# A change to a kernel

A Trainium2 kernel in raw Bass. Each change is traced through the code before it is run; then its result is given, and at the end why.

## The inputs

From the reference program:

~~~python
D_MODEL = 1024
BATCH = 1
SEQ = 1024
DEPTH = 1
DEC_BATCH = 8
DEC_SEQ = 8
PAST_LEN = 1024
PAGE_SIZE = 128
HEAD_DIM = 64
HEADS_PER_GROUP = 4
GROUPS = ((128, 1), (512, 4), (2048, 16))
N_GROUPS = 3
N_ATT_HEADS = N_GROUPS * HEADS_PER_GROUP
ATT_W = N_ATT_HEADS * HEAD_DIM
ATT_OUT_W = HEADS_PER_GROUP * HEAD_DIM
CONV_W = D_MODEL // 2
CONV_K = 3
D_FF = 4 * D_MODEL
N_BUCKETS = 32
MAX_DISTANCE = 2048
BLOCK = 128
EPS = 1e-6
SCALE = HEAD_DIM ** -0.5
SPLITS = (ATT_W, ATT_W, ATT_W, CONV_W, CONV_W, CONV_W, D_MODEL, D_MODEL)
PROJ_W = 3 * ATT_W + 3 * CONV_W + 2 * D_MODEL
kernel_name = "hybrid_dilated_attn_gated_conv_step"
_drawn_inputs = setup_inputs
def setup_inputs(seed: int = 0) -> dict:
    key = jax.random.key(seed)
    ks = jax.random.split(key, 20)
    f32 = jnp.float32
    n = lambda k, shape, s: jax.random.normal(k, shape, f32) * s
    wb = [min(win, PAST_LEN) for win, _ in GROUPS]
    return {
        "x_prompt": n(ks[0], (BATCH, SEQ, D_MODEL), 1.0),
        "x_sample": n(ks[1], (DEC_BATCH, DEC_SEQ, D_MODEL), 1.0),
        "cache_kv_g0": n(ks[2], (DEPTH, DEC_BATCH, wb[0], 2, HEADS_PER_GROUP, HEAD_DIM), 1.0),
        "cache_kv_g1": n(ks[3], (DEPTH, DEC_BATCH, wb[1], 2, HEADS_PER_GROUP, HEAD_DIM), 1.0),
        "cache_kv_g2": n(ks[4], (DEPTH, DEC_BATCH, wb[2], 2, HEADS_PER_GROUP, HEAD_DIM), 1.0),
        "state_conv": n(ks[5], (DEPTH, DEC_BATCH, CONV_K - 1, CONV_W), 1.0),
        "w_in": n(ks[6], (DEPTH, D_MODEL, PROJ_W), D_MODEL ** -0.5),
        "w_att_out": n(ks[7], (DEPTH, ATT_OUT_W, D_MODEL), ATT_OUT_W ** -0.5),
        "w_conv_out": n(ks[8], (DEPTH, CONV_W, D_MODEL), CONV_W ** -0.5),
        "w_o": n(ks[9], (DEPTH, D_MODEL, D_MODEL), D_MODEL ** -0.5),
        "conv_w": n(ks[10], (DEPTH, CONV_K, CONV_W), CONV_K ** -0.5),
        "conv_b": n(ks[11], (DEPTH, CONV_W), 0.02),
        "rel_bias": n(ks[12], (N_BUCKETS, N_ATT_HEADS), 0.5),
        "norm_mix": 1.0 + n(ks[13], (DEPTH, D_MODEL), 0.05),
        "norm_mlp": 1.0 + n(ks[14], (DEPTH, D_MODEL), 0.05),
        "w_ff1": n(ks[15], (DEPTH, D_MODEL, D_FF), D_MODEL ** -0.5),
        "w_ff2": n(ks[16], (DEPTH, D_FF, D_MODEL), D_FF ** -0.5),
        "norm_final": 1.0 + n(ks[17], (D_MODEL,), 0.05),
    }
def setup_inputs(seed=0):
    import zlib
    import numpy as np
    out = dict(_drawn_inputs(seed))
    spreads = {}
    factors = {'conv_b': 5.296}
    for name, (base, spread) in spreads.items():
        noise = np.random.default_rng([zlib.crc32(name.encode()), seed]).standard_normal(out[name].shape)
        drawn = base * np.exp(spread * noise) if base else spread * noise
        out[name] = __import__('jax').numpy.asarray(drawn.astype(out[name].dtype))
    for name, factor in factors.items():
        out[name] = (out[name] * factor).astype(out[name].dtype)
    return out
~~~

## The kernel

This version passes the check below. Parts that the changes do not touch are left out, as marked.

~~~python
from contextlib import ExitStack
import numpy as np
import concourse.bass as bass
from concourse import mybir
F32 = mybir.dt.float32
F32R = mybir.dt.float32r
ACT = mybir.ActivationFunctionType
ALU = mybir.AluOpType
AX_X = mybir.AxisListType.X
ds = bass.ds
P = 128
D = 1024
KD = D // P
SEQ = 1024
NB_S, T_S = 8, 8
SAMP = NB_S * T_S
TOK = SEQ + SAMP
TILES = 9
GROUPS = ((128, 1), (512, 4), (2048, 16))
NG, NH, HD = 3, 4, 64
ATT_W = NG * NH * HD
GW = NH * HD
CONV_W = 512
FC = CONV_W // P
D_FF = 4096
N_BUCKETS, MAX_DISTANCE = 32, 2048
EPS = 1e-6
SCALE = HD ** -0.5
NEG = -1e30
# ... lines 30 to 35 stand in the diff
S_QKV, S_PROMPT, S_SAMPLE, S_GATE, S_MIX, S_OUT, S_MLP, S_END = 0, 18, 30, 46, 54, 62, 70, 134
def bucket(dist):
    n = np.asarray(dist)
    exact = N_BUCKETS // 2
    large = exact + (np.log(np.maximum(n, 1) / exact) / np.log(MAX_DISTANCE / exact)
                     * (N_BUCKETS - exact)).astype(np.int32)
    return np.where(n < exact, n, np.minimum(large, N_BUCKETS - 1))
def bias_selector():
    sel = np.zeros((N_BUCKETS + 1, NG, TABLE), np.float32)
    for g, (win, dil) in enumerate(GROUPS):
        for w in range(TABLE):
            rel = DIAG0 - w
            if 0 <= rel <= win // dil:
                sel[bucket(rel * dil), g, w] = 1.0
            else:
                sel[N_BUCKETS, g, w] = NEG
    return sel.reshape(N_BUCKETS + 1, NG * TABLE)
# ... lines 53 to 64 left out
class Step:
    def __init__(self, c, *terms):
        self.c, self.terms, self.p = c, terms, c % 2
        self.s, self.before = c, c // 2
        for factor, reg in terms:
            self.s = reg * factor + self.s
            self.before = reg * (factor // 2) + self.before
    def __add__(self, n):
        return Step(self.c + n, *self.terms)
def flat(ap):
    return ap.rearrange("p o t -> p (o t)")
def above_zero(value):
# ... lines 77 to 83 stand in the diff
def build(nc, x_p, x_s, ckv, state, w_in, w_att, w_conv, w_o, conv_w, conv_b, rel_bias, g_mix,
          g_mlp, w_ff1, w_ff2, g_fin, selector, identity, y_p, y_s, kvp, conv_p, kvs, conv_s):
    es = ExitStack()
    base = 16640
    at = lambda name, shape, off, dt=F32: nc.alloc_sbuf_tensor_at(name, list(shape), dt, offset=base + off)
    RA, RB, RC, RW, RD = 0, 69632, 139264, 174080, 198656
    xhi = at("xhi", [P, KD, TOK], RA, F32R)
    xlo = at("xlo", [P, KD, TOK], RA + 34816, F32R)
    mhi = at("mhi", [P, KD, TOK], RA, F32R)
    mlo = at("mlo", [P, KD, TOK], RA + 34816, F32R)
# ... lines 94 to 98 left out
    onehot = at("onehot", [N_BUCKETS + 1, NG * TABLE], RC)
    btab = at("btab", [12, NG * TABLE], RC + 4608)
    relb = at("relb", [N_BUCKETS + 1, 12], RC + 9216)
    rows = at("rows", [20, CONV_W], RC + 9280)
    grow = at("grow", [KD, P], RC + 11328)
    toe2 = at("toe2", [P, NH, P], RC + 11840)
    bhi = at("bhi", [P, FC, TOK], RC, F32R)
    blo = at("blo", [P, FC, TOK], RC + 17408, F32R)
    x2 = at("x2", [P, KD, TOK], RC)
    ident = at("ident", [P, P], RD)
    cT = at("cT", [P, FC * 20], RD + 512)
    g2c = at("g2c", [P, KD], RD + 832)
# ... lines 111 to 114 left out
    us = at("us", [P, NB_S, T_S + 2], RD + 2400)
    csb = at("csb", [P, FC, 18], RD + 2720)
    bias_s = at("bias_s", [32, 1176], RD + 3008)
    cst = at("cst", [18, CONV_W], RD + 7712)
    cO = at("cO", [P, 2, NG, P], RD + 7712)
    cC = at("cC", [P, 2, NG, P], RD + 10784)
# ... lines 121 to 125 left out
    xt = at("xt", [P, TILES, D], RB)
# ... lines 127 to 129 left out
    tm = [at(f"tm{p}", [P, TILES, P], RB + 53760 + 4608 * p) for p in range(2)]
# ... lines 131 to 137 left out
    U = at("U", [P, FC, TOK], RB + 47104)
    z = at("z", [P, TOK], RB + 64512)
    kvc = at("kvc", [P, TILES, 2 * GW], RB)
    kTs = at("kTs", [P, 2, TILES * P], RB + 18432)
# ... lines 142 to 145 left out
    kst = at("kst", [P, 6, T_S], RB + 34432)
    vn = at("vn", [NG * T_S, GW], RB + 34624)
# ... lines 148 to 154 left out
    xp = [at(f"xp{p}", [P, TILES, P], RB + 8192 + 4608 * p) for p in range(2)]
# ... lines 156 to 168 left out
    bank = [es.enter_context(nc.psum_tensor(f"bank{i}", [P, 512], F32)) for i in range(8)]
    scratch = lambda name, shape: nc.dram_tensor(name, shape, F32, kind="Internal").ap()
    d_T = scratch("d_T", [3, ATT_W, TOK])
    d_tm = scratch("d_tm", [2, NG, TILES, P, GW])
    d_bt = scratch("d_bt", [12, NG, TABLE])
    d_skew = scratch("d_skew", [12, P * TABLE])
    d_toe2 = scratch("d_toe2", [NH, P, P])
    d_O = scratch("d_O", [NG * NH, HD, SEQ])
    d_st = scratch("d_st", [NG * NH, 16, P])
    d_c = scratch("d_c", [NG, NH, 8, P])
    d_m = scratch("d_m", [KD, P, TOK])
    def sem(name):
        return es.enter_context(nc.semaphore(name))
# ... lines 182 to 188 stand in the diff
    x_sq, rs_d, rs_a = sem("x_squares"), sem("rstd_by_dve"), sem("rstd_root")
    x_scaled, x_pe, x_hi, x_lo = sem("x_scaled"), sem("x_turned"), sem("x_hi"), sem("x_lo")
    stg_a = sem("stage_prompt_tail")
    stg_st = [sem("stage_stored0"), sem("stage_stored1")]
    tm_pe, tm_a, tm_d = sem("token_major_turned"), sem("token_major_by_act"), sem("token_major_by_dve")
    tm_st = [sem("token_major_stored0"), sem("token_major_stored1")]
    u_in = [sem("unit_in0"), sem("unit_in1")]
    s_pe, s_d, s_a = sem("scores"), sem("scores_biased"), sem("scores_exp")
    pt_pe, pt_a, pt_d = sem("probs_turned"), sem("probs_by_act"), sem("probs_by_dve")
    pv_pe, o_a, o_d = sem("values"), sem("out_by_act"), sem("out_by_dve")
    o_st = [sem("out_stored0"), sem("out_stored1")]
    cs_d, cs_pe, cs_ev, cs_st = sem("state_gathered"), sem("state_turned"), sem("state_copied"), sem("state_stored")
    z_a, z_d, b_hi, b_lo = sem("z_first_term"), sem("z_terms"), sem("b_hi"), sem("b_lo")
    cf_in, cf_d, cf_a, cf_st = sem("stats_in"), sem("coef_by_dve"), sem("coef_exp"), sem("coef_stored")
    q_zero, k_in, q_in, v_in = sem("q_zeroed"), sem("sample_keys_in"), sem("sample_queries_in"), sem("sample_values_in")
    kt_pe, kt_a, kt_d = sem("keys_turned"), sem("keys_by_act"), sem("keys_by_dve")
    xq_pe, xq_d, xq_a, rl_d = sem("sample_scores"), sem("sample_biased"), sem("sample_exp"), sem("sample_sums")
    sv_pe, sn_d, so_pe, ats_a = sem("sample_values"), sem("sample_normed"), sem("sample_out_turned"), sem("sample_out")
    mb_d, m_st = sem("gated_convolution"), sem("gates_stored")
    cm_in, cm_d, at_hi, at_lo = sem("combine_in"), sem("combined"), sem("att_hi"), sem("att_lo")
    res_in, mix_in = [sem("residual_in0"), sem("residual_in1")], [sem(f"mix_in{j}") for j in range(KD)]
    res_pe, res_d = sem("residual_turned"), sem("residual_copied")
    mt_p, m_hi, m_lo = sem("mixed"), sem("m_hi"), sem("m_lo")
    sq_a, sqa_p, h_hi, h_lo = sem("x2_squares"), sem("squares_added"), sem("h_hi"), sem("h_lo")
    ones_p, n2_pe, r2_d = sem("ones_set"), sem("norm2_sum"), sem("norm2")
    f_rel, f_hi, f_lo, y_d = sem("relu"), sem("f_hi"), sem("f_lo"), sem("mlp_added")
    gf_in, one_p, yT_d, sqf_a, ssf_p = sem("g_final_in"), sem("one_set"), sem("y_weighted"), sem("y_squares"), sem("y_squares_added")
    yn_pe, yn_d, yr_a = sem("y_norms"), sem("y_rstd"), sem("y_root")
    yt_pe, yt_a, yt_d = sem("y_turned"), sem("y_normed_by_act"), sem("y_normed_by_dve")
    y_st = [sem(f"y_stored{i}") for i in range(3)]
# ... lines 219 to 256 left out
    def _(sp):
        def weights(src, nk, st_):
            if above_zero(st_.s - 1):
                sp.wait_ge(w_lo, st_.s - 1)
            sp.dma_start(wr[st_.p][:, 0:nk, :], src).then_inc(w_raw[st_.p], 16)
        for t in range(TILES):
            if t < 8:
                sp.dma_start(xt[:, t, :], x_p[0, t * P:(t + 1) * P, :]).then_inc(x_in[t], 16)
            else:
                sp.dma_start(xt[0:SAMP, 8, :], xs_dram).then_inc(x_in[t], 16)
            if t in (2, 5):
# ... lines 268 to 311 stand in the diff
            for k in range(6):
                weights(W_IN[:, :, ds(i * ATT_W + (ATT_W + k * P), P)], KD, Step(6 + k, (6, i)))
        def unit_weights(g, i, p):
            weights(W_IN[:, :, ds(i * (2 * P) + (prompt_col[g] + p * P), P)], KD, Step(S_PROMPT + 4 * g + p, (2, i)))
        for p in range(2):
            sp.wait_ge(stg_st[p], 16 * 4)
            sp.wait_ge(tm_st[p], tm_total(p) + 16 * TM_STORES[0])
        sp.wait_ge(toe_st, 16 * 13)
        def unit(g, i, p):
            h = i * 2 + p
# ... lines 322 to 324 left out
            sp.dma_start(qT[p][:], d_T[0, rows_, 0:SEQ]).then_inc(u_in[p], 16)
            sp.dma_start(kT[p][:], d_T[1, rows_, 0:SEQ]).then_inc(u_in[p], 16)
            sp.dma_start(vU[p][:], d_tm[1, g, 0:8, :, ds(i * (2 * HD) + p * HD, HD)].rearrange("i p e -> p i e")).then_inc(u_in[p], 16)
            if g == 2:
                sp.dma_start(bU[p][:, P:2 * P], d_toe2[ds(h, 1)].rearrange("h p c -> (h p) c")).then_inc(u_in[p], 16)
            else:
                skewed = d_skew[ds(i * 2 + (NH * g + p), 1), P - 1:P - 1 + (TABLE - 1) * P]
                sp.dma_start(bU[p][:], skewed.rearrange("h (p c) -> (h p) c", c=TABLE - 1)[:, 0:2 * P]).then_inc(u_in[p], 16)
# ... lines 333 to 347 left out
        def conv_weights(b):
            weights(W_CONV[:, :, ds(b * P, P)], FC, Step(S_SAMPLE, (2, b)))
# ... lines 350 to 357 left out
        def query_loads(b):
            for h in range(NH):
                half = 64 * (h % 2)
                sp.dma_start(qbd[half:half + 64, h // 2::2, h * T_S:(h + 1) * T_S],
                             d_T[0].rearrange("(g h e) t -> h e g t", g=NG, h=NH)[h, :, :, ds(b * T_S + SEQ, T_S)]).then_inc(q_in, 16)
            sp.dma_start(kst[:], d_T[1].rearrange("(j p) t -> p j t", p=P)[:, :, ds(b * T_S + SEQ, T_S)]).then_inc(q_in, 16)
        def value_loads(b):
# ... lines 365 to 369 left out
            for g in range(NG):
                sp.dma_start(vn[g * T_S:(g + 1) * T_S, :], d_tm[1, g, 8, ds(b * T_S, T_S), :]).then_inc(v_in, 16)
        def combine_loads(n):
            for hp in range(2):
                sp.dma_start(cO[:, hp, :, :],
                             d_O.rearrange("(g q h) e t -> q (h e) g t", g=NG, q=2)[hp, :, :, ds(n * P, P)]).then_inc(cm_in, 16)
                for h2 in range(2):
                    sp.dma_start(cC[64 * h2:64 * h2 + 64, hp, :, :],
                                 bass.AP(d_c.tensor, n * P + (2 * hp + h2) * SEQ, [[0, 64], [NH * SEQ, NG], [1, P]])).then_inc(cm_in, 16)
# ... lines 379 to 389 left out
        for k in range(2):
            for g in range(NG):
                stats = lambda h: ((g * NH + h) * 16 + 8 * k) * P
                dil = GROUPS[g][1]
                run = P // dil
                if g == 0:
                    sp.dma_start(cf[:, 3 * k, :], bass.AP(d_st.tensor, stats(0), [[16 * P, NH], [P, 8], [1, P]])).then_inc(cf_in, 16)
                else:
                    for h in range(NH):
                        sp.dma_start(cf[8 * h:8 * h + 8, 3 * k + g, :],
                                     bass.AP(d_st.tensor, stats(h), [[run, 8], [SEQ // dil, dil], [1, run]])).then_inc(cf_in, 16)
        sp.wait_ge(cs_st, 32)
        def sequence_loads(b):
# ... lines 403 to 410 left out
            if isinstance(b, int):
                sp.wait_ge(cf_d, 14)
                for g in range(NG):
                    sp.dma_start(d_c[g].rearrange("h t c -> (h t) c"), cf[:, 13 + g, :]).then_inc(cf_st, 16)
                sp.wait_ge(cf_st, 48)
            else:
                wait_apart(sp, tab_in, (cm_d, b * 3 - 3))
# ... lines 418 to 457 left out
        with nc.allow_non_contiguous_dma(reason="one column per 128 features"):
# ... lines 459 to 467 left out
        for t in range(TILES):
# ... lines 469 to 477 left out
    def _(pe):
# ... lines 479 to 491 left out
                last = pe.matmul(bank[c][:, 0:n], wl[st_.p][:, k, :], a, start=False, stop=(k == nk - 1))
            if k1 in (None, nk):
                last.then_inc(ready, 1)
        def late(st_, hi, lo, split, ks):
            def tile(k):
                if k == 0:
                    pe.wait_ge(split, ks[0])
                if k in ks:
                    pe.wait_ge(split, k + 1)
            for c in range(3):
# ... lines 502 to 523 stand in the diff
                    last = pe.transpose(bank[3 + n % 4][:, k * P:k * P + w],
                                        xt[0:w, t, (4 * half + k) * P:(4 * half + k + 1) * P], ident[0:w, 0:w])
                last.then_inc(x_pe, 1)
        def turn(kv, k, grp):
            if grp == 0:
# ... lines 529 to 545 stand in the diff
        with pe.Fori(0, 2) as i:
            for k in range(6):
                for c in range(3):
                    chunk(Step(6 + k, (6, i)), KD, c, xhi, xlo)
                    if k:
                        turn(i * 6 + (k - 1), k - 1, c)
            for c in range(3):
                turn(i * 6 + 5, 5, c)
        def scores(g, i, p, j):
            if j == 0:
# ... lines 556 to 567 left out
        def turn_probs(g, i, p, j):
# ... lines 569 to 571 left out
            for n in (2 * j, 2 * j + 1):
                c0 = (n % 2) * 256
                if blocks(g)[n]:
                    pe.transpose(out[:, c0:c0 + P], pS[:, n, 0:P], ident[:])
                last = pe.transpose(out[:, c0 + P:c0 + 256], pS[:, n, P:2 * P], ident[:])
# ... lines 577 to 587 left out
        def turn_stats(g, i, p):
            ring_free(g, i, p, 4)
            pe.transpose(bank[6 + (5 * p + 4) % 2][0:16, 0:P], st[p][:], ident[:]).then_inc(pt_pe, 1)
        pe.wait_ge(tm_d, 24)
        pe.wait_ge(tm_a, 12)
        for g in range(NG):
            if g == 2:
                pe.wait_ge(cs_d, 2)
                pe.wait_ge(s_d, 64)
                for f in range(FC):
                    last = pe.transpose(bank[3][0:18, f * P:(f + 1) * P], csb[:, f, :], ident[:])
# ... lines 599 to 619 left out
        def turn_keys(b, j):
# ... lines 621 to 623 left out
            for n, (hp, tile) in enumerate(KEYS[j]):
                last = pe.transpose(bank[6 + j % 2][:, n * P:(n + 1) * P], kvc[:, tile, hp * P:(hp + 1) * P], ident[:])
            last.then_inc(kt_pe, 1)
        def sample_scores(b):
# ... lines 628 to 635 left out
            for g in range(NG):
# ... lines 637 to 644 left out
        def turn_sample_probs(b):
            wait_apart(pe, tab_in, (kt_d, b * 4 + 2))
            pe.wait_ge(xq_a, b * 3 + 3)
            for n, c0 in enumerate([0] + [152 + P * m for m in range(8)]):
                pe.transpose(bank[7][:, 32 * n:32 * n + 32], xs[:, c0:c0 + P], ident[0:32, 0:32])
            pe.transpose(bank[7][0:24, 288:320], xs[:, P:P + 24], ident[0:32, 0:32]).then_inc(kt_pe, 1)
        def sample_values(b):
            pe.wait_ge(v_in, b * 112 + 112)
            wait_apart(pe, tab_in, (kt_d, b * 4 + 4))
            pe.matmul(bank[3][0:32, 0:GW], pTs[0:24, 288:320], vn[:], start=True, stop=False)
            for n in range(TILES):
                last = pe.matmul(bank[3][0:32, 0:GW], pTs[:, 32 * n:32 * n + 32], kvc[:, n, GW:2 * GW],
                                 start=False, stop=(n == TILES - 1))
            last.then_inc(sv_pe, 1)
        def turn_sample_out(b):
            wait_apart(pe, tab_in, (sn_d, b + 1))
            for hp in range(2):
                last = pe.transpose(bank[4][:, 32 * hp:32 * hp + 32], osn[:, hp * P:(hp + 1) * P], ident[0:32, 0:32])
            last.then_inc(so_pe, 1)
        def sample(b):
            st0 = Step(S_SAMPLE, (2, b))
            if isinstance(b, int):
                for c in range(3):
                    chunk(st0, FC, c, bhi, blo)
                for j in range(5):
                    turn_keys(b, j)
            else:
                turn_keys(b, 0)
                turn_keys(b, 1)
                chunk(st0, FC, 0, bhi, blo)
# ... lines 675 to 677 left out
                chunk(st0, FC, 1, bhi, blo)
                turn_keys(b, 4)
                chunk(st0, FC, 2, bhi, blo)
# ... lines 681 to 694 left out
        with pe.Fori(0, 4) as i:
            for p in range(2):
# ... lines 697 to 701 left out
                for t in range(TILES):
                    w = rows_of(t)
                    last = pe.transpose(bank[3 + t // 4][:, (t % 4) * P:(t % 4) * P + w], xp[p][0:w, t, :], ident[0:w, 0:w])
# ... lines 705 to 752 left out
        for t in range(TILES):
            w = rows_of(t)
            pe.wait_ge(yT_d, 3 * KD - 3 + sum((t * P + w) > t0 for t0, _ in CH))
            for half in range(2):
# ... lines 757 to 759 left out
                for k in range(4):
                    last = pe.transpose(bank[n % 6][0:w, k * P:(k + 1) * P], yT[:, 4 * half + k, t * P:t * P + w], ident[:])
                last.then_inc(yt_pe, 1)
            if t == 2:
# ... lines 764 to 766 left out
                for v in range(TILES):
                    cut = slice(v * P, v * P + rows_of(v))
                    pe.matmul(bank[6][0:rows_of(v), v:v + 1], ssf[:, cut], one[:], start=True, stop=False)
                    last = pe.matmul(bank[6][0:rows_of(v), v:v + 1], sqf[1][:, cut], one[:], start=False, stop=True)
                last.then_inc(yn_pe, 1)
    @block.scalar
    def _(act):
        def split_hi(st_, nk):
            act.wait_ge(w_raw[st_.p], st_.before * 16 + 16)
            if above_zero(st_.s * 3 - 3):
                act.wait_ge(ready, st_.s * 3 - 3)
# ... lines 778 to 789 stand in the diff
            act.wait_ge(x_in[t], 16)
            if t:
                act.wait_ge(x_sq, t)
            act.activation(junk[0:w, :], xt[0:w, t, :], ACT.Square, accum_out=ssq[0:w, t:t + 1]).then_inc(x_sq, 1)
        def root_x(n):
            act.wait_ge(rs_d, 5 * n + 1)
            act.activation(rst[:, 1, 3 * n:3 * n + 3], rst[:, 0, 3 * n:3 * n + 3], ACT.Sqrt).then_inc(rs_a, 1)
        def split_x_hi(t):
            w = rows_of(t)
            for half in range(2):
                n = 2 * t + half
                act.wait_ge(x_pe, n + 1)
                act.activation(xhi[:, 4 * half:4 * half + 4, t * P:t * P + w],
                               bank[3 + n % 4][:].rearrange("p (k t) -> p k t", k=4)[:, :, 0:w], ACT.Copy).then_inc(x_hi, 1)
# ... lines 804 to 816 left out
        def token_major(kv, i, k):
            act.wait_ge(tm_pe, kv * 3 + 2)
            act.wait_ge(tm_st[k % 2], tm_before(k, i))
            act.activation(tm[k % 2][:, 4:8, :], bank[4][:].rearrange("p (i c) -> p i c", i=4), ACT.Copy).then_inc(tm_a, 1)
        def token_major_store(kv, i, k):
# ... lines 822 to 827 left out
            def part(out):
                return out.rearrange("l b n k h e -> (l b n) k (h e)")[:, ds(i, 1), cols].rearrange("n k c -> n (k c)")
            act.dma_start(part(kvs[g]), tm[p][0:SAMP, 8, :]).then_inc(tm_st[p], 16)
            out = part(kvp[g])
# ... lines 832 to 839 left out
        def qkv_step(st_, d_part, k, kv, i):
            p, g = k % 2, k // 2
            split_hi(st_ + 1, KD)
            if above_zero(st_.before * 16):
                act.wait_ge(stg_st[p], st_.before * 16)
            if kv is not None:
                act.wait_ge(tm_pe, i * 18 + 3 * max(k - 1, 0))
            chunk_in(st_, 0)
            act.activation(*stage_chunk(p, g, 0), ACT.Copy).then_inc(taken[0], 1)
            if kv is not None and k:
                token_major(kv - 1, i, k - 1)
            chunk_in(st_, 2)
            act.activation(*stage_chunk(p, g, 2), ACT.Copy).then_inc(stg_a, 1)
            act.activation(stg[p][:, SEQ:TOK], bank[2][:, SEQ - CH[2][0]:CH[2][1]], ACT.Copy).then_inc(taken[2], 1)
            act.wait_ge(stg_a, st_.s + 1)
            for c in range(3):
                act.wait_ge(taken[c], st_.s + 1)
# ... lines 857 to 863 stand in the diff
                qkv_step(Step(6 + k, (6, i)), d_T[ds(i + 1, 1)].rearrange("o f t -> (o f) t"), k, i * 6 + k, i)
            token_major(i * 6 + 5, i, 5)
            token_major_store(i * 6 + 5, i, 5)
        def exps(g, i, p, j):
            for n in (2 * j, 2 * j + 1):
                lo = 0 if blocks(g)[n] else P
                act.wait_ge(s_d, i * 16 + (32 * g + 8 * p + n + 1))
                act.activation(pS[:, n, lo:2 * P], pS[:, n, lo:2 * P], ACT.Exp, bias=st[p][:, n:n + 1], scale=-1.0,
                               accum_out=st[p][:, 8 + n:9 + n]).then_inc(s_a, 1)
        def prompt_chunk(g, st_, f, c):
            t0, n = CH[c]
            if g == 0 and c != 1:
# ... lines 876 to 879 left out
                act.activation(col(U, f, FC, t0, t0 + n), bank[c][:, 0:n], ACT.Copy).then_inc(taken[c], 1)
            if g == 2:
                act.wait_ge(taken[c], st_.s + 1)
                act.activation(col(bhi, f, FC, t0, t0 + n), z[:, t0:t0 + n], ACT.Copy).then_inc(b_hi, 1)
        def probs_act(g, i, p, j):
# ... lines 885 to 887 left out
            act.activation(*probs_copy(g, j, bank[6 + (5 * p + j) % 2]), ACT.Copy).then_inc(pt_a, 1)
        for g in range(NG):
            if g == 2:
                act.wait_ge(toe_st, 16 * 13)
# ... lines 892 to 894 left out
            with act.Fori(0, 2) as i:
                for p in range(2):
                    st_ = Step(S_PROMPT + 4 * g + p, (2, i))
                    f, u = i * 2 + p, i * 2 + (4 * g + p)
                    if g == 2:
                        act.wait_ge(b_lo, f * 3)
                        cz = f * 20
                        act.activation(z[:], col(U, f, FC, 0, TOK), ACT.Identity, scale=cT[:, ds(cz + 18, 1)],
                                       bias=cT[:, ds(cz + 19, 1)]).then_inc(z_a, 1)
# ... lines 904 to 918 left out
                    act.activation(*out_copy(g, p, 1), ACT.Copy).then_inc(o_a, 1)
                    act.wait_ge(pt_pe, i * 10 + (20 * g + 5 * p + 5))
                    act.activation(stT[p][:], bank[6 + (5 * p + 4) % 2][0:16, 0:P], ACT.Copy).then_inc(pt_a, 1)
# ... lines 922 to 926 left out
        def keys_act(b, j):
            act.wait_ge(kt_pe, b * 6 + (j + 1))
            if j < 4:
                c0 = P + 512 * (j % 2)
                act.activation(kTs[:, j // 2, c0:c0 + 512], bank[6][:], ACT.Copy).then_inc(kt_a, 1)
            else:
                act.activation(kTs[:, :, 0:P], bank[6][:, 0:256].rearrange("p (k c) -> p k c", k=2), ACT.Copy).then_inc(kt_a, 1)
        def coefficients_act():
            for g in range(NG):
                act.wait_ge(cf_d, 3 + g)
                act.activation(cf[:, 7 + g, :], cf[:, 7 + g, :], ACT.Exp).then_inc(cf_a, 1)
        def combined_hi(n):
            act.wait_ge(cf_st, 48)
            act.wait_ge(cm_d, n * 3 + 3)
            act.activation(athi[:, :, ds(n * P, P)], cS[:], ACT.Copy).then_inc(at_hi, 1)
        def sample_out(b):
            act.wait_ge(so_pe, b + 1)
            for h in range(NH):
                half, hp = 64 * (h % 2), h // 2
                act.activation(ats[half:half + 64, hp, ds(b * T_S, T_S)],
                               bank[4][half:half + 64, 32 * hp + 8 * h:32 * hp + 8 * h + 8], ACT.Copy).then_inc(ats_a, 1)
        def sample(b):
# ... lines 949 to 954 left out
            act.activation(bb[:, 0:352], bank[0][:, 0:352], ACT.Copy).then_inc(taken[0], 1)
# ... lines 956 to 960 left out
            act.activation(bb[:, 720:TOK], bank[2][:, 0:368], ACT.Copy).then_inc(taken[2], 1)
            split_hi(st0 + 2, KD)
            act.wait_ge(xq_d, b * 4 + 4)
            for k, (c0, w) in enumerate(((0, 152), (152, 512), (664, 512))):
                act.activation(xs[:, c0:c0 + w], xs[:, c0:c0 + w], ACT.Exp, bias=sm[:, 3:4], scale=-1.0,
# ... lines 966 to 983 left out
        def gate_act(i, p):
            j, st_ = i * 2 + p, Step(S_GATE + p, (2, i))
            split_hi(st_ + 1, KD)
            if isinstance(i, int) and p == 0:
# ... lines 988 to 990 left out
                act.activation(athi[:, :, SEQ:TOK], ats[:], ACT.Copy).then_inc(at_hi, 1)
# ... lines 992 to 1002 left out
        def m_split_hi(j, p):
            act.wait_ge(mt_p, j + 1)
            act.activation(col(mhi, j, KD, 0, TOK), mt[p][:], ACT.Copy).then_inc(m_hi, 1)
# ... lines 1006 to 1013 left out
        with act.Fori(0, 4) as i:
            for p in range(2):
# ... lines 1016 to 1019 left out
                act.activation(col(hhi, j, KD, 0, TOK), col(x2, j, KD, 0, TOK), ACT.Copy, scale=g2c[:, ds(j, 1)]).then_inc(h_hi, 1)
                wait_apart(act, tab_in, (sqa_p, j))
                act.activation(sq2[:], col(x2, j, KD, 0, TOK), ACT.Square).then_inc(sq_a, 1)
        def up_act(q, i, p):
            st_ = Step(S_MLP + p, (16, q), (2, i))
            split_hi(st_ + 1, KD)
            for c, (t0, n) in enumerate(CH):
# ... lines 1027 to 1032 left out
                act.activation(col(fhi, i * 2 + p, KD, t0, t0 + n), r[:, 0:n], ACT.Copy).then_inc(f_hi, 1)
# ... lines 1034 to 1045 left out
        def squares(i, p):
# ... lines 1047 to 1052 left out
            else:
                wait_apart(act, tab_in, (y_d, i * 6 + 3 * (3 * KD + p + 1)), (ssf_p, j - 1))
# ... lines 1055 to 1066 left out
        act.activation(rst[:, 1, 0:TILES], rst[:, 0, 0:TILES], ACT.Sqrt).then_inc(yr_a, 1)
        act.wait_ge(yn_d, 6)
        for t in range(TILES):
# ... lines 1070 to 1073 left out
            act.activation(yt[t % 3][0:w, 0:512], bank[(2 * t) % 6][0:w, :], ACT.Copy,
                           scale=rst[0:w, 4, t:t + 1]).then_inc(yt_a, 1)
    @block.vector
    def _(dve):
# ... lines 1078 to 1082 left out
        def chunk_in(st_, c):
            dve.wait_ge(ready, st_.s * 3 + (c + 1))
        def rstd(sem_d, base, sem_a, roots, sl):
            v, root, r, t, y = (rst[sl[0], k, sl[1]] for k in (0, 1, 4, 2, 3))
            dve.wait_ge(sem_a, roots)
            dve.reciprocal(r, root).then_inc(sem_d, 1)
            dve.wait_ge(sem_d, base + 1)
            dve.scalar_tensor_tensor(t, r, 1.0, r, ALU.mult, ALU.mult).then_inc(sem_d, 1)
            dve.wait_ge(sem_d, base + 2)
            dve.scalar_tensor_tensor(y, t, -0.5, v, ALU.mult, ALU.mult).then_inc(sem_d, 1)
# ... lines 1093 to 1101 stand in the diff
            dve.tensor_scalar(rst[:, 0, cut], ssq[:, cut], 1.0 / D, EPS, ALU.mult, ALU.add).then_inc(rs_d, 1)
            rstd(rs_d, 5 * n + 1, rs_a, n + 1, (slice(None), cut))
        def scale_x(t):
            w = rows_of(t)
            dve.scalar_tensor_tensor(xt[0:w, t, :], xt[0:w, t, :], rst[0:w, 4, t:t + 1], gb[0:w, :],
                                     ALU.mult, ALU.mult).then_inc(x_scaled, 1)
        def split_x_lo(t):
            w = rows_of(t)
            for half in range(2):
                n = 2 * t + half
                cut = (slice(None), slice(4 * half, 4 * half + 4), slice(t * P, t * P + w))
                dve.wait_ge(x_hi, n + 1)
                dve.tensor_tensor(xlo[cut], bank[3 + n % 4][:].rearrange("p (k t) -> p k t", k=4)[:, :, 0:w],
                                  f32(xhi[cut]), ALU.subtract).then_inc(x_lo, 1)
        rstd_x(0)
        dve.wait_ge(gb_in, 16)
# ... lines 1118 to 1138 left out
        def qkv_step(st_, k, kv, i):
            p, g = k % 2, k // 2
            split_lo(st_ + 1, KD)
            if kv is not None and k:
                token_major(kv - 1, i, k - 1, 0)
            if above_zero(st_.before * 16):
                dve.wait_ge(stg_st[p], st_.before * 16)
            if kv is not None:
                dve.wait_ge(tm_pe, i * 18 + 3 * max(k - 1, 0))
            chunk_in(st_, 1)
# ... lines 1149 to 1155 stand in the diff
                qkv_step(Step(6 + k, (6, i)), k, i * 6 + k, i)
            token_major(i * 6 + 5, i, 5, 0)
            token_major(i * 6 + 5, i, 5, 2)
        def bias_scores(g, i, p, j):
            if j == 0:
                dve.wait_ge(u_in[p], i * 64 + 64 * (2 * g + 1))
                dve.wait_ge(pt_pe, i * 10 + (20 * g + 5 * p))
            wait_apart(dve, tab_in, (s_pe, i * 8 + (16 * g + 4 * p + j + 1)))
            for n in (2 * j, 2 * j + 1):
                lo = 0 if blocks(g)[n] else P
                c0 = (n % 2) * 256
                dve.tensor_tensor_reduce(pS[:, n, lo:2 * P], bank[3 + j % 2][:, c0 + lo:c0 + 256], bU[p][:, lo:2 * P],
                                         -SCALE, HUGE, ALU.add, ALU.min, st[p][:, n:n + 1]).then_inc(s_d, 1)
        def z_terms(f, i):
            w = lambda k: cT[:, ds(f * 20 + (16 + k), 1)]
            last = lambda n: dve.wait_ge(z_d, f * 6 + n)
            dve.tensor_copy(us[:, :, 0:2], cT[:, ds(f * 20, 16)].rearrange("p (b k) -> p b k", k=2)).then_inc(z_d, 1)
            dve.tensor_copy(us[:, :, 2:2 + T_S], col(U, f, FC, SEQ, TOK).rearrange("p (b t) -> p b t", t=T_S)).then_inc(z_d, 1)
            zs = z[:, SEQ:TOK].rearrange("p (b t) -> p b t", t=T_S)
            dve.wait_ge(z_a, f + 1)
            for k in (1, 0):
                last(2 if k else 4)
                dve.scalar_tensor_tensor(z[:, 2 - k:SEQ], col(U, f, FC, 0, SEQ - 2 + k), w(k), z[:, 2 - k:SEQ],
                                         ALU.mult, ALU.add).then_inc(z_d, 1)
                dve.scalar_tensor_tensor(zs, us[:, :, k:k + T_S], w(k), zs, ALU.mult, ALU.add).then_inc(z_d, 1)
            last(6)
        def prompt_chunk(g, st_, f, c):
            t0, n = CH[c]
            if g == 0 and c == 1:
# ... lines 1185 to 1188 left out
                dve.tensor_copy(col(U, f, FC, t0, t0 + n), bank[c][:, 0:n]).then_inc(taken[c], 1)
            if g == 1:
                chunk_in(st_, c)
                u = col(U, f, FC, t0, t0 + n)
                dve.tensor_tensor(u, bank[c][:, 0:n], u, ALU.mult).then_inc(taken[c], 1)
            if g == 2:
# ... lines 1195 to 1197 left out
                dve.tensor_tensor(col(blo, f, FC, t0, t0 + n), z[:, t0:t0 + n], f32(col(bhi, f, FC, t0, t0 + n)),
# ... lines 1199 to 1203 left out
        for g in range(NG):
# ... lines 1205 to 1207 left out
            if g == 2:
                dve.tensor_copy(csb[:, :, 0:2], U[:, :, SEQ - 2:SEQ]).then_inc(cs_d, 1)
                dve.tensor_copy(csb[:, :, 2:18].rearrange("p f (b k) -> p f b k", k=2),
                                U[:, :, SEQ:TOK].rearrange("p f (b t) -> p f b t", t=T_S)[:, :, :, T_S - 2:T_S]).then_inc(cs_d, 1)
# ... lines 1212 to 1242 left out
        def coefficient_exponents():
# ... lines 1244 to 1248 left out
            for g in range(NG):
                dve.tensor_tensor(like(T(7 + g), g), like(T(6), g), by_token(T(g), g), ALU.subtract).then_inc(cf_d, 1)
        def coefficients():
            for g in range(NG):
# ... lines 1253 to 1261 left out
            for g in range(NG):
# ... lines 1263 to 1282 left out
        def sample(b):
# ... lines 1284 to 1291 left out
            wait_apart(dve, tab_in, (xq_pe, b + 1), (kt_pe, b * 6))
            for k, (c0, w, src) in enumerate(((0, 152, 3), (152, 512, 4), (664, 512, 5))):
                dve.tensor_tensor_reduce(xs[:, c0:c0 + w], bank[src][0:32, 0:w], bias_s[:, c0:c0 + w],
                                         -SCALE, HUGE, ALU.add, ALU.min, sm[:, k:k + 1]).then_inc(xq_d, 1)
# ... lines 1296 to 1323 left out
        dve.wait_ge(sb_in, 16 * 33)
# ... lines 1325 to 1364 left out
        with dve.Fori(0, 4) as i:
            for p in range(2):
# ... lines 1367 to 1373 left out
                dve.scalar_tensor_tensor(col(hlo, j, KD, 0, TOK), col(x2, j, KD, 0, TOK), g2c[:, ds(j, 1)],
# ... lines 1375 to 1436 left out
        rstd(yn_d, 2, yr_a, 1, (slice(None), slice(0, TILES)))
        for t in range(TILES):
            w = rows_of(t)
            dve.wait_ge(yt_pe, 2 * t + 2)
            if t >= 3:
                dve.wait_ge(y_st[t % 3], 16 * (t // 3))
            dve.tensor_scalar(yt[t % 3][0:w, 512:D], bank[(2 * t + 1) % 6][0:w, :], rst[0:w, 4, t:t + 1], None,
                              ALU.mult).then_inc(yt_d, 1)
    @block.gpsimd
    def _(pool):
        pool.memset(relb[N_BUCKETS:N_BUCKETS + 1, :], 1.0).then_inc(relb_one, 1)
        pool.wait_ge(relb_one, 1)
        pool.memset(ssq[:], 1.0).then_inc(ssq_one, 1)
        pool.wait_ge(ssq_one, 1)
# ... lines 1451 to 1456 stand in the diff
        pool.wait_ge(q_zero, 1)
        for j in range(KD):
            for c in range(3):
                pool.wait_ge(taken[c], S_MIX + 1 + j)
            pool.wait_ge(mix_in[j], 16)
            pool.tensor_tensor(mt[j % 2][:], mt[j % 2][:], ml[j][:], ALU.add).then_inc(mt_p, 1)
            pool.wait_ge(mt_p, j + 1)
        pool.wait_ge(at_lo, 9)
        pool.wait_ge(q_zero, 1)
        pool.memset(ones[:], 1.0).then_inc(ones_p, 1)
# ... lines 1467 to 1480 left out
_INS = ["x_prompt", "x_sample", "cache_kv_g0", "cache_kv_g1", "cache_kv_g2", "state_conv", "w_in", "w_att_out",
        "w_conv_out", "w_o", "conv_w", "conv_b", "rel_bias", "norm_mix", "norm_mlp", "w_ff1", "w_ff2", "norm_final"]
_OUTS = [(1, SEQ, D), (NB_S, T_S, D), (1, 1, 128, 2, 4, 64), (1, 1, 512, 2, 4, 64), (1, 1, 1024, 2, 4, 64),
         (1, 1, 2, CONV_W), (1, NB_S, T_S, 2, 4, 64), (1, NB_S, T_S, 2, 4, 64), (1, NB_S, T_S, 2, 4, 64),
         (1, NB_S, 2, CONV_W)]
def kernel(**inputs):
# ... lines 1487 to 1493 left out
    given["selector"] = bias_selector()
    given["identity"] = _np.eye(P, dtype=_np.float32)
# ... lines 1496 to 1499 left out
    build(nc, args["x_prompt"], args["x_sample"], [args[f"cache_kv_g{g}"] for g in range(NG)], args["state_conv"],
          args["w_in"][0], args["w_att_out"][0], args["w_conv_out"][0], args["w_o"][0], args["conv_w"], args["conv_b"],
          args["rel_bias"], args["norm_mix"], args["norm_mlp"], args["w_ff1"][0], args["w_ff2"][0], args["norm_final"],
          args["selector"], args["identity"], o[0], o[1], o[2:5], o[5], o[6:9], o[9])
    r = _run(nc, [arrays], core_ids=[0])
    return tuple(r.results[0][f"out_{i}_dram"] for i in range(len(_OUTS)))
~~~

## The check

Each version is built for the chip and then run in the instruction-level simulator with its race detector on. The run must end, and the outputs must be finite and agree with the reference within bounds. A version can fail by a data race, a semaphore race, a deadlock, NaN or inf, wrong values, a read of memory that it has not written, or a refusal by the build. The simulator fills memory that was never written with NaN and refuses most reads of bytes that still belong to an earlier tile.

## Change 1, to the kernel above

~~~diff
--- before.py
+++ after.py
@@ -30,6 +30,7 @@
 HUGE = 3e38
 CH = ((0, 352), (352, 368), (720, 368))
 TABLE = 384
+WARM = (36, 2)
 DIAG0 = 255
 COL_Q, COL_B, COL_C, COL_H, COL_GA, COL_GB = 0, 2304, 2816, 3328, 3840, 4864
 PROJ_W = 5888
@@ -77,7 +78,7 @@
     return not isinstance(value, int) or value > 0
 def wait_apart(eng, tab_in, *waits):
     values = [v if isinstance(v, int) else eng.compute_val(v) for _, v in waits]
-    eng.wait_ge(tab_in, 16 * 7)
+    eng.wait_ge(tab_in, 16 * 6)
     for (sem, _), value in zip(waits, values):
         if above_zero(value):
             eng.wait_ge(sem, value)
@@ -182,7 +183,7 @@
     w_raw = [sem("weights_in0"), sem("weights_in1")]
     w_hi, w_lo, ready = sem("weights_hi"), sem("weights_lo"), sem("chunk_ready")
     taken = [sem(f"chunk{c}_taken") for c in range(3)]
-    tab_in, gb_in, x_in = sem("tables_in"), sem("g_mix_in"), [sem(f"x_in{t}") for t in range(TILES)]
+    id_in, tab_in, gb_in, x_in = sem("identity_in"), sem("tables_in"), sem("g_mix_in"), [sem(f"x_in{t}") for t in range(TILES)]
     relb_one, ssq_one, toe_neg, sbias_neg = sem("mask_row_set"), sem("ssq_set"), sem("toeplitz_masked"), sem("sample_bias_masked")
     bt_pe, bt_a, bt_st, const_d = sem("table_multiplied"), sem("table_copied"), sem("table_stored"), sem("constants_copied")
     toe_in, toe_st, sb_in = sem("toeplitz_in"), sem("toeplitz_stored"), sem("sample_bias_in")
@@ -268,44 +269,15 @@
                 k = t // 5
                 weights(W_IN[:, :, k * P:(k + 1) * P], KD, Step(k))
             if t == 0:
-                sp.dma_start(ident[:], identity).then_inc(tab_in, 16)
-                sp.dma_start(onehot[:], selector).then_inc(tab_in, 16)
-                sp.dma_start(relb[0:N_BUCKETS, :], rel_bias).then_inc(tab_in, 16)
-                sp.dma_start(rows[0:16, :], state.rearrange("l b k c -> (l b k) c")).then_inc(tab_in, 16)
-                sp.dma_start(rows[16:19, :], conv_w[0]).then_inc(tab_in, 16)
-                sp.dma_start(rows[19:20, :], conv_b).then_inc(tab_in, 16)
-                sp.dma_start(grow[:], g_mlp[0].rearrange("(k p) -> k p", p=P)).then_inc(tab_in, 16)
+                sp.dma_start(ident[:], identity).then_inc(id_in, 16)
             if t == 1:
                 sp.dma_start(gb[:], bass.AP(g_mix.tensor, 0, [[0, P], [1, D]])).then_inc(gb_in, 16)
-        sp.wait_ge(bt_st, 16)
-        table = lambda g, h: ((g * NH + h) * NG + g) * TABLE
-        for g in range(NG):
-            for h in range(NH):
-                sp.dma_start(d_skew[g * NH + h].rearrange("(p c) -> p c", c=TABLE),
-                             bass.AP(d_bt.tensor, table(g, h), [[0, P], [1, TABLE]])).then_inc(toe_st, 16)
-        sp.wait_ge(toe_st, 16 * 12)
-        sp.wait_ge(toe_neg, 1)
-        for h in range(NH):
-            for r in range(2):
-                sp.dma_start(toe2[64 * r:64 * r + 64, h, 64 * r:64 * r + 64],
-                             bass.AP(d_skew.tensor, (2 * NH + h) * P * TABLE + DIAG0, [[TABLE - 1, 64], [1, 64]])).then_inc(toe_in, 16)
-        sp.wait_ge(toe_in, 16 * 8)
-        sp.dma_start(d_toe2.rearrange("h p c -> p h c"), toe2[:]).then_inc(toe_st, 16)
-        sp.wait_ge(sbias_neg, 1)
-        rowh = NG * TABLE
-        sp.dma_start(bias_s[:, 0:136], bass.AP(d_skew.tensor, P - 1, [[P * TABLE, NH], [TABLE - 1, T_S], [1, 136]])).then_inc(sb_in, 16)
-        with nc.allow_non_contiguous_dma(reason="a few single biases"):
-            for t in range(T_S):
-                r, q = t % 4, t // 4
-                part = bias_s[t:32:T_S, :]
-                sp.dma_start(part[:, 152 + P * r:152 + P * r + P],
-                             bass.AP(d_bt.tensor, table(1, 0) + 127 - q, [[rowh, NH], [1, P]])).then_inc(sb_in, 16)
-                sp.dma_start(part[:, 136 + r:144:4],
-                             bass.AP(d_bt.tensor, table(1, 0) + DIAG0 - q, [[rowh, NH], [1, 2]])).then_inc(sb_in, 16)
-                sp.dma_start(part[:, 664 + P * r + 64 * q:664 + P * r + 64 * q + 64],
-                             bass.AP(d_bt.tensor, table(2, 0) + 191, [[rowh, NH], [1, 64]])).then_inc(sb_in, 16)
-                sp.dma_start(part[:, 144 + t:145 + t],
-                             bass.AP(d_bt.tensor, table(2, 0) + DIAG0, [[rowh, NH], [1, 1]])).then_inc(sb_in, 16)
+        sp.dma_start(onehot[:], selector).then_inc(tab_in, 16)
+        sp.dma_start(relb[0:N_BUCKETS, :], rel_bias).then_inc(tab_in, 16)
+        sp.dma_start(rows[0:16, :], state.rearrange("l b k c -> (l b k) c")).then_inc(tab_in, 16)
+        sp.dma_start(rows[16:19, :], conv_w[0]).then_inc(tab_in, 16)
+        sp.dma_start(rows[19:20, :], conv_b).then_inc(tab_in, 16)
+        sp.dma_start(grow[:], g_mlp[0].rearrange("(k p) -> k p", p=P)).then_inc(tab_in, 16)
         for k in range(2, 6):
             weights(W_IN[:, :, k * P:(k + 1) * P], KD, Step(k))
         with sp.Fori(0, 2) as i:
@@ -502,22 +474,21 @@
                 chunk(st_, KD, c, hi, lo, tile if c == 0 else None, 0, ks[0])
             for c in range(3):
                 chunk(st_, KD, c, hi, lo, tile if c == 0 else None, ks[0], KD)
-        pe.wait_ge(tab_in, 16 * 7)
-        pe.wait_ge(relb_one, 1)
-        for g in range(NG):
-            pe.matmul(bank[3 + g][0:12, 0:TABLE], relb[:], onehot[:, g * TABLE:(g + 1) * TABLE],
-                      start=True, stop=True).then_inc(bt_pe, 1)
-        for f in range(FC):
-            pe.transpose(bank[6][:, 20 * f:20 * f + 20], rows[:, f * P:(f + 1) * P], ident[0:20, 0:20])
-        pe.transpose(bank[6][:, 80:88], grow[:], ident[0:KD, 0:KD]).then_inc(bt_pe, 1)
+        def tables():
+            pe.wait_ge(x_lo, 2 * TILES)
+            pe.wait_ge(tab_in, 16 * 6)
+            pe.wait_ge(relb_one, 1)
+            for g in range(NG):
+                pe.matmul(bank[3 + g][0:12, 0:TABLE], relb[:], onehot[:, g * TABLE:(g + 1) * TABLE],
+                          start=True, stop=True).then_inc(bt_pe, 1)
+            for f in range(FC):
+                pe.transpose(bank[6][:, 20 * f:20 * f + 20], rows[:, f * P:(f + 1) * P], ident[0:20, 0:20])
+            pe.transpose(bank[6][:, 80:88], grow[:], ident[0:KD, 0:KD]).then_inc(bt_pe, 1)
         def turn_x(t):
             w = rows_of(t)
             pe.wait_ge(x_scaled, t + 1)
             for half in range(2):
                 n = 2 * t + half
-                if n == 0:
-                    pe.wait_ge(bt_a, 3)
-                    pe.wait_ge(const_d, 2)
                 if above_zero(n - 3):
                     pe.wait_ge(x_lo, n - 3)
                 for k in range(4):
@@ -529,17 +500,25 @@
                 pe.wait_ge(stg_a, kv + 7)
                 for c in range(3):
                     pe.wait_ge(taken[c], kv + 7)
-                pe.wait_ge(x_lo, 2 * TILES)
+                pe.wait_ge(bt_a, 3)
+                pe.wait_ge(const_d, 2)
             wait_apart(pe, tab_in, (tm_a if grp == 1 else tm_d, kv if grp == 1 else kv * 2))
             for i in range(4 * grp, min(4 * grp + 4, TILES)):
                 w = rows_of(i)
                 last = pe.transpose(bank[3 + grp][0:w, (i % 4) * P:(i % 4) * P + P], stg[k % 2][:, i * P:i * P + w], ident[:])
             last.then_inc(tm_pe, 1)
+        def keep_warm(n):
+            for _ in range(n):
+                pe.matmul(bank[7][:, 0:P], ident[:], ident[:], start=True, stop=True)
+        pe.wait_ge(id_in, 16)
+        keep_warm(WARM[0])
         for c in range(3):
             for t in range(3 * c, 3 * c + 3):
                 turn_x(t)
+                keep_warm(WARM[1])
             pe.wait_ge(x_lo, 6 * c + 6)
             chunk(Step(0), KD, c, xhi, xlo)
+        tables()
         for s in range(1, 6):
             for c in range(3):
                 chunk(Step(s), KD, c, xhi, xlo)
@@ -778,12 +757,6 @@
             act.activation(wh[st_.p][:, 0:nk, :], wr[st_.p][:, 0:nk, :], ACT.Copy).then_inc(w_hi, 1)
         def chunk_in(st_, c):
             act.wait_ge(ready, st_.s * 3 + (c + 1))
-        act.wait_ge(bt_pe, 3)
-        for g in range(NG):
-            act.activation(btab[:, g * TABLE:(g + 1) * TABLE], bank[3 + g][0:12, 0:TABLE], ACT.Copy,
-                           scale=1.0 / SCALE).then_inc(bt_a, 1)
-        act.wait_ge(bt_a, 3)
-        act.dma_start(d_bt.rearrange("h g w -> h (g w)"), btab[:]).then_inc(bt_st, 16)
         act.wait_ge(ssq_one, 1)
         def square_x(t):
             w = rows_of(t)
@@ -857,7 +830,14 @@
             act.dma_start(d_part[k * P:(k + 1) * P, :], stg[p][:]).then_inc(stg_st[p], 16)
             if kv is not None and k:
                 token_major_store(kv - 1, i, k - 1)
-        for k in range(6):
+        qkv_step(Step(0), d_T[0], 0, None, 0)
+        act.wait_ge(bt_pe, 3)
+        for g in range(NG):
+            act.activation(btab[:, g * TABLE:(g + 1) * TABLE], bank[3 + g][0:12, 0:TABLE], ACT.Copy,
+                           scale=1.0 / SCALE).then_inc(bt_a, 1)
+        act.wait_ge(bt_a, 3)
+        act.dma_start(d_bt.rearrange("h g w -> h (g w)"), btab[:]).then_inc(bt_st, 16)
+        for k in range(1, 6):
             qkv_step(Step(k), d_T[0], k, None, 0)
         with act.Fori(0, 2) as i:
             for k in range(6):
@@ -1093,9 +1073,6 @@
             dve.wait_ge(sem_d, base + 3)
             dve.scalar_tensor_tensor(r, y, 1.5, r, ALU.add, ALU.mult).then_inc(sem_d, 1)
             dve.wait_ge(sem_d, base + 4)
-        dve.wait_ge(bt_pe, 4)
-        dve.tensor_copy(cT[:], bank[6][:, 0:80]).then_inc(const_d, 1)
-        dve.tensor_copy(g2c[:], bank[6][:, 80:88]).then_inc(const_d, 1)
         def rstd_x(n):
             dve.wait_ge(x_sq, 3 * n + 3)
             cut = slice(3 * n, 3 * n + 3)
@@ -1149,7 +1126,11 @@
             dve.tensor_copy(*stage_chunk(p, g, 1)).then_inc(taken[1], 1)
             if kv is not None and k:
                 token_major(kv - 1, i, k - 1, 2)
-        for k in range(6):
+        qkv_step(Step(0), 0, None, 0)
+        dve.wait_ge(bt_pe, 4)
+        dve.tensor_copy(cT[:], bank[6][:, 0:80]).then_inc(const_d, 1)
+        dve.tensor_copy(g2c[:], bank[6][:, 80:88]).then_inc(const_d, 1)
+        for k in range(1, 6):
             qkv_step(Step(k), k, None, 0)
         with dve.Fori(0, 2) as i:
             for k in range(6):
@@ -1451,6 +1432,35 @@
         pool.memset(toe2[:], NEG / SCALE).then_inc(toe_neg, 1)
         pool.wait_ge(toe_neg, 1)
         pool.memset(bias_s[:], NEG / SCALE).then_inc(sbias_neg, 1)
+        pool.wait_ge(bt_st, 16)
+        table = lambda g, h: ((g * NH + h) * NG + g) * TABLE
+        for g in range(NG):
+            for h in range(NH):
+                pool.dma_start(d_skew[g * NH + h].rearrange("(p c) -> p c", c=TABLE),
+                             bass.AP(d_bt.tensor, table(g, h), [[0, P], [1, TABLE]])).then_inc(toe_st, 16)
+        pool.wait_ge(toe_st, 16 * 12)
+        pool.wait_ge(toe_neg, 1)
+        for h in range(NH):
+            for r in range(2):
+                pool.dma_start(toe2[64 * r:64 * r + 64, h, 64 * r:64 * r + 64],
+                             bass.AP(d_skew.tensor, (2 * NH + h) * P * TABLE + DIAG0, [[TABLE - 1, 64], [1, 64]])).then_inc(toe_in, 16)
+        pool.wait_ge(toe_in, 16 * 8)
+        pool.dma_start(d_toe2.rearrange("h p c -> p h c"), toe2[:]).then_inc(toe_st, 16)
+        pool.wait_ge(sbias_neg, 1)
+        rowh = NG * TABLE
+        pool.dma_start(bias_s[:, 0:136], bass.AP(d_skew.tensor, P - 1, [[P * TABLE, NH], [TABLE - 1, T_S], [1, 136]])).then_inc(sb_in, 16)
+        with nc.allow_non_contiguous_dma(reason="a few single biases"):
+            for t in range(T_S):
+                r, q = t % 4, t // 4
+                part = bias_s[t:32:T_S, :]
+                pool.dma_start(part[:, 152 + P * r:152 + P * r + P],
+                             bass.AP(d_bt.tensor, table(1, 0) + 127 - q, [[rowh, NH], [1, P]])).then_inc(sb_in, 16)
+                pool.dma_start(part[:, 136 + r:144:4],
+                             bass.AP(d_bt.tensor, table(1, 0) + DIAG0 - q, [[rowh, NH], [1, 2]])).then_inc(sb_in, 16)
+                pool.dma_start(part[:, 664 + P * r + 64 * q:664 + P * r + 64 * q + 64],
+                             bass.AP(d_bt.tensor, table(2, 0) + 191, [[rowh, NH], [1, 64]])).then_inc(sb_in, 16)
+                pool.dma_start(part[:, 144 + t:145 + t],
+                             bass.AP(d_bt.tensor, table(2, 0) + DIAG0, [[rowh, NH], [1, 1]])).then_inc(sb_in, 16)
         pool.wait_ge(pv_pe, 24)
         pool.wait_ge(sbias_neg, 1)
         pool.memset(qbd[:], 0.0).then_inc(q_zero, 1)
~~~

### Trace

1. The diff, in order.
 - `WARM = (36, 2)` is added.
 - `wait_apart` asks `tab_in` for 96 instead of 112.
 - The semaphore `id_in` is new.
 - SP: `ident` now signals `id_in`. The six other table loads move behind the nine `x` loads. The `d_skew`, `toe2`, `d_toe2` and `bias_s` DMAs leave SP.
 - PE: the table products become `tables()`, run after Step 0, on banks 3 to 6. `turn_x` loses the waits on `bt_a` and `const_d`. `turn` loses the `x_lo` wait and gains those two. `keep_warm` writes bank 7.
 - ACT: the `btab` copies and the `d_bt` store move behind `qkv_step(Step(0), ...)`.
 - DVE: the `cT` and `g2c` copies move likewise.
 - Pool: it takes the DMAs that SP gave up.

2. Counts of `tab_in`. SP now issues onehot, relb, rows 0:16, rows 16:19, rows 19:20 and grow. That is six loads, 96 in all. `tables()` and `wait_apart` both ask for 96, which is the full total, so no partial completion can satisfy them. A literal 112 in an omitted line would hang; every printed use is 96.

3. Reads of `ident`. The first reader is `keep_warm(36)` on PE, directly behind `pe.wait_ge(id_in, 16)`. One DMA feeds that semaphore, so 16 means landed. Later PE transposes follow the wait. No other printed engine reads `ident`.

4. `keep_warm` operands. `bank[7][:, 0:P]` is 128 fp32, 512 bytes, inside one 2 KiB bank. Both operands are `[128,128]` F32 in SBUF. Could its `first_mm` break an open sum? The zero region is bank 7 only, and Step 0 accumulates in banks 0 to 2. Bank 7 is next written by PE itself for the probabilities, and the Trainium skill says matmuls start and complete in program order. Readers there wait for `pt_pe` of those later transposes.

5. First use of banks 3 to 6. With the table work gone from the start, `turn_x(0)` writes bank 3 as its first user, so nothing is left for the removed waits to guard. For n = 4 (bank 3 again), `x_lo >= 1` is required. DVE gives that only after `x_hi >= 1`, so both readers are done. For n = 17 the wait is 14, which covers n = 13, the previous user of bank 4.

6. `tables()` on banks 3 to 6. It waits for `x_lo >= 18`. DVE's increment 18 follows its wait on `x_hi >= 18`, so ACT's and DVE's reads of all four banks are over. The products write `[12,384]` in banks 3, 4 and 5, and the transposes write columns 0 to 88 of bank 6. `relb` row 32 comes from Pool under `relb_one`, and rows 0 to 31 come by DMA under `tab_in`. `rows` is filled for 0:16, 16:19 and 19:20, which are all 20 partitions read.

7. Next writers of these banks. `turn` for group 0 at kv = 0 writes bank 3 after `bt_a >= 3` and `const_d >= 2`; groups 1 and 2 follow on PE and write banks 4 and 5. `bt_a` at 3 means ACT has read banks 3 to 5, and `const_d` at 2 means DVE has read bank 6. Is the dropped `x_lo` wait missed? PE already passed `x_lo >= 18` in `tables()`. Steps 1 to 5 use banks 0 to 2 only. Closed.

8. Can the engines wait in a circle?
 - SP: `weights(Step(0))` and `Step(1)` carry no `w_lo` wait, since s − 1 is −1 and 0. The table loads then go out with no wait. `Step(2)` needs `w_lo >= 1`, from DVE's Step 0 split.
 - PE finishes the three Step 0 chunks, then needs `tab_in`, `relb_one` and `x_lo`. None of them depends on ACT's or DVE's work after Step 0.
 - ACT inside `qkv_step(Step(0))` splits weights 1 (3·1 − 3 = 0, no `ready` wait), then waits for `ready` and for `taken[1] >= 1` from DVE. It then waits for `bt_pe >= 3`, with PE on its way to `tables()`.
 - DVE takes chunk 1 and waits for `bt_pe >= 4`.
 - PE's Step 1 needs the weights already split in the Step 0 calls and chunks already taken.
 No cycle.

9. Pool's chain. Pool waits for `bt_st >= 16`, which ACT issues after `bt_a >= 3`, so `btab` is complete. Twelve `d_skew` stores reach 192 and are waited for in full before `toe2` is loaded. Eight `toe2` loads reach 128, waited in full, before the `d_toe2` store takes `toe_st` to 208. `bias_s` gets 1 + 8·4 = 33 loads, matching DVE's `16 * 33`. Its memset is closed by `sbias_neg`. At t = 0 the strided piece is columns 136 and 140, at t = 4 the same columns on other partitions. Destinations stay disjoint.

10. Are the moved DMAs legal on Pool? They are plain F32 copies with no transpose and no PSUM, which software descriptor generation accepts. The single-element pieces keep `allow_non_contiguous_dma`. SBUF use starts at 16640, above the 16 KiB descriptor scratch. The largest table store has 128 runs of 1536 bytes, far below anything the skill names as a fixed count for SP; for Pool's ring it gives only the carveout size.

11. Waits lost to SP. It no longer waits for `bt_st`, `toe_neg`, `toe_in` or `sbias_neg`. Its readers of `d_skew` and `d_toe2` are the unit loads, behind `sp.wait_ge(toe_st, 16 * 13)`. Pool next waits for `pv_pe >= 24`, which needs units that need `toe_st`; Pool has already issued those DMAs by then.

12. Lifetimes in RC. `onehot`, `btab`, `relb`, `rows`, `grow` and `toe2` end at RC + 13888, inside `bhi` (17408 bytes). ACT writes `bhi` only at g = 2, behind `toe_st >= 208`, after `bt_st` and `toe2`'s last read. PE's reads precede the turns that ACT waited for through `tm_pe`. Might `junk` or `gb` share RC, now that ACT squares before the tables are read? Their placement is omitted. The gap in RB from 36864 to 53760 is 16896 bytes, exactly two staging rows of 4352 plus two 4096-byte rows, which suggests they live there; this is not proven.

13. `cT` and `g2c` readers. DVE's copies precede `const_d >= 2` on PE, which precedes the first `tm_pe`. ACT and DVE both wait for `tm_pe` in the loop before using `cT` at g = 2, so the same-engine read on DVE is also ordered.

14. Weighing. The riskiest new access is `tables()` reusing banks 3 to 6 between the x transposes and the kv turns. It is closed by `pe.wait_ge(x_lo, 2 * TILES)` before it and `pe.wait_ge(bt_a, 3)` with `pe.wait_ge(const_d, 2)` after it. What remains is omitted placement and any hidden `tab_in` literal. The forecast is that the version passes.

Verdict before the run: it passes the check (chance of passing: 86 in 100).

### Result

The version passed the check.

## Why change 1 passed

A near version failed with a data race:

~~~text
RaceCondition: Single-core race (core 0)
WRITE(onehot_61) without proper synchronization with prior op WRITE(onehot_61) that updates tables_in to 16, but this WRITE only waited on tables_in >= 0. Both are SDMA packets (numbered per (queue, engine) ring, over the whole run, in the order their producers registered them): prior is packets on HWDGE queue of SP (qSPDynamicHW) engines 0,1,2,3,4,5,6,7,8,9,10 (#2 on engine 0); current is packets on HWDGE queue of SP (qSPDynamicHW) engines 0,1,2,3,4,5,6,7,8,9,10 (#10 on engine 0): same ring (engine 0), but no packet from #2 up to (not including) #10 carries DMB or WB, and a bit on the later p [cut]
[cut]
~~~

From that version to this one:

~~~diff
--- before.py
+++ after.py
@@ -31,5 +31,5 @@
 CH = ((0, 352), (352, 368), (720, 368))
 TABLE = 384
-WARM = (24, 3)
+WARM = (36, 2)
 DIAG0 = 255
 COL_Q, COL_B, COL_C, COL_H, COL_GA, COL_GB = 0, 2304, 2816, 3328, 3840, 4864
@@ -273,10 +273,10 @@
             if t == 1:
                 sp.dma_start(gb[:], bass.AP(g_mix.tensor, 0, [[0, P], [1, D]])).then_inc(gb_in, 16)
-            sp.dma_start(onehot[:], selector).then_inc(tab_in, 16)
-            sp.dma_start(relb[0:N_BUCKETS, :], rel_bias).then_inc(tab_in, 16)
-            sp.dma_start(rows[0:16, :], state.rearrange("l b k c -> (l b k) c")).then_inc(tab_in, 16)
-            sp.dma_start(rows[16:19, :], conv_w[0]).then_inc(tab_in, 16)
-            sp.dma_start(rows[19:20, :], conv_b).then_inc(tab_in, 16)
-            sp.dma_start(grow[:], g_mlp[0].rearrange("(k p) -> k p", p=P)).then_inc(tab_in, 16)
+        sp.dma_start(onehot[:], selector).then_inc(tab_in, 16)
+        sp.dma_start(relb[0:N_BUCKETS, :], rel_bias).then_inc(tab_in, 16)
+        sp.dma_start(rows[0:16, :], state.rearrange("l b k c -> (l b k) c")).then_inc(tab_in, 16)
+        sp.dma_start(rows[16:19, :], conv_w[0]).then_inc(tab_in, 16)
+        sp.dma_start(rows[19:20, :], conv_b).then_inc(tab_in, 16)
+        sp.dma_start(grow[:], g_mlp[0].rearrange("(k p) -> k p", p=P)).then_inc(tab_in, 16)
         for k in range(2, 6):
             weights(W_IN[:, :, k * P:(k + 1) * P], KD, Step(k))
~~~

The easiest place to break is the six table loads that SP now issues behind the nine `x` loads. Here `sp.dma_start(onehot[:], selector).then_inc(tab_in, 16)` and its five followers stand outside `for t in range(TILES)`. Each destination is written once, and `tab_in` ends at 6 · 16 = 96, exactly what `pe.wait_ge(tab_in, 16 * 6)` and `wait_apart` ask.

In the near version the same six lines stood inside the loop, so each was issued nine times, 54 loads that would take `tab_in` to 864. The message names `onehot` written against `onehot`. Counting SP's queue on engine 0 from 0: x tile 0, `ident`, `onehot` (#2), `relb`, three `rows` loads, `grow` (#7), x tile 1, `gb` (#9), `onehot` again (#10). The first raises `tables_in` to 16; the second waited only for 0. The 33 rows spread over 11 engines, as the message lists.

The deciding rule is in the message and agrees with the Trainium skill: one ring does not order two writes; a wait on the completion semaphore does. A second hazard there, likely and not run: a wait for 96 could be met by increments of different trips before every first load had landed.

Bank reuse, the other moved risk, is held by `pe.wait_ge(x_lo, 2 * TILES)` before the products and by `pe.wait_ge(bt_a, 3)` and `pe.wait_ge(const_d, 2)` in `turn`.

On a chip. No chip run of this version is shown, and a pass in the simulator leaves that open.

The trace in hindsight. The forecast was right. Step 2 decided it: six loads, each issued once, 96 in all, and both printed waits ask for the full total. Step 1 had already placed the loads "behind the nine `x` loads", the very point on which the near version differs. Steps 5 to 7 close the bank reuse, steps 9 and 11 the DMAs moved to Pool. One detail is false: step 10 calls a store of 128 runs of 1536 bytes (192 KiB, a `d_skew` store) the largest, but the `d_toe2` store that Pool also took over moves 512 runs of 512 bytes (256 KiB); the verdict did not turn on it. The result settles step 2's doubt about a literal 112 in a left-out line and, for the simulator only, step 10's doubt about Pool's descriptor ring. Step 12 rested on a left-out placement of `junk` and `gb` and guessed it from a 16896-byte gap; the pass shows no harmful overlap but does not confirm that layout.

To carry over. When one-off DMA loads move next to or out of a Python loop, check their indentation: count how often each destination is written and whether the semaphore's total equals the value its waits ask for.
